# Two-bank X chain with joined high/low moving operands in the gate products, and five feed-forward rounds with a re-timed weight-sum schedule

A Trainium2 kernel in Tile, reviewed for correctness before it was run.

## The reference

~~~python
import math
import jax, jax.numpy as jnp
from jax import lax
import numpy as np
D_MODEL = 1024
BATCH = 1
SEQ = 512
DEPTH = 2
N_A = DEPTH // 2
N_B = DEPTH - N_A
CONV_W = 3
HEAD_DIM = 64
N_HEADS = D_MODEL // HEAD_DIM
N_KV_HEADS = 4
GROUP = N_HEADS // N_KV_HEADS
WINDOW = 128
BLOCK = 128
ROT_DIM = HEAD_DIM // 4
ROPE_THETA = 500000.0
D_FF = ((8 * D_MODEL // 3 + 255) // 256) * 256
EPS = 1e-6
NEG = -1e30
kernel_name = "yoco_shortconv_swa_sink_hybrid"
def rmsnorm(x, g):
    xf = x.astype(jnp.float32)
    r = lax.rsqrt(jnp.mean(xf * xf, axis=-1, keepdims=True) + EPS)
    return (xf * r).astype(x.dtype) * g
def rope_tables(seq_len, dtype):
    inv_freq = ROPE_THETA ** (-jnp.arange(0, ROT_DIM, 2, dtype=jnp.float32) / ROT_DIM)
    ang = jnp.arange(seq_len, dtype=jnp.float32)[:, None] * inv_freq[None, :]
    return jnp.cos(ang)[:, None, :].astype(dtype), jnp.sin(ang)[:, None, :].astype(dtype)
def partial_rotary(t, cos, sin):
    half = ROT_DIM // 2
    t1, t2, rest = t[..., :half], t[..., half:ROT_DIM], t[..., ROT_DIM:]
    return jnp.concatenate([t1 * cos - t2 * sin, t2 * cos + t1 * sin, rest], axis=-1)
def causal_depthwise_conv3(u, w):
    s = u.shape[1]
    up = jnp.pad(u, ((0, 0), (CONV_W - 1, 0), (0, 0)))
    return up[:, 0:s] * w[0] + up[:, 1:s + 1] * w[1] + up[:, 2:s + 2] * w[2]
def short_conv_mixer(h, w_in, conv_w, w_out):
    bcx = h @ w_in
    b_gate, c_gate, u = jnp.split(bcx, 3, axis=-1)
    y = b_gate * causal_depthwise_conv3(c_gate * u, conv_w)
    return y @ w_out
def swiglu(h, w_gate_up, w_down):
    g, u = jnp.split(h @ w_gate_up, 2, axis=-1)
    return (jax.nn.silu(g) * u) @ w_down
def sliding_window_sink_attention(q, k, v, sinks):
    bsz, s = q.shape[0], q.shape[1]
    nb = s // BLOCK
    qb = q.reshape(bsz, nb, BLOCK, N_KV_HEADS, GROUP, HEAD_DIM)
    def with_prev(t):
        tb = t.reshape(bsz, nb, BLOCK, N_KV_HEADS, HEAD_DIM)
        prev = jnp.concatenate([jnp.zeros_like(tb[:, :1]), tb[:, :-1]], axis=1)
        return jnp.concatenate([prev, tb], axis=2)
    kk, vv = with_prev(k), with_prev(v)
    scale = 1.0 / math.sqrt(HEAD_DIM)
    scores = jnp.einsum('bnqhgd,bnkhd->bnhgqk', qb, kk).astype(jnp.float32) * scale
    qi = jnp.arange(BLOCK)[:, None]
    kj = jnp.arange(2 * BLOCK)[None, :]
    diff = BLOCK + qi - kj
    band = (diff >= 0) & (diff < WINDOW)
    not_pad = (jnp.arange(nb)[:, None, None] > 0) | (kj[None] >= BLOCK)
    valid = band[None] & not_pad
    scores = jnp.where(valid[None, :, None, None], scores, NEG)
    sink = jnp.broadcast_to(
        sinks.astype(jnp.float32).reshape(N_KV_HEADS, GROUP)[None, None, :, :, None, None],
        scores.shape[:-1] + (1,))
    probs = jax.nn.softmax(jnp.concatenate([scores, sink], axis=-1), axis=-1)[..., :-1]
    out = jnp.einsum('bnhgqk,bnkhd->bnqhgd', probs.astype(v.dtype), vv)
    return out.reshape(bsz, s, N_HEADS * HEAD_DIM)
def setup_inputs(seed: int = 0) -> dict:
    key = jax.random.key(seed)
    ks = jax.random.split(key, 24)
    f32 = jnp.float32
    D, F = D_MODEL, D_FF
    QD = N_HEADS * HEAD_DIM
    KVD = N_KV_HEADS * HEAD_DIM
    def nrm(k, shape, fan_in):
        return jax.random.normal(k, shape, f32) * (fan_in ** -0.5)
    def gain(k, shape):
        return 1.0 + 0.05 * jax.random.normal(k, shape, f32)
    return {
        "x": jax.random.normal(ks[0], (BATCH, SEQ, D), f32),
        "a_pre_norm": gain(ks[1], (N_A, D)),
        "a_w_in": nrm(ks[2], (N_A, D, 3 * D), D),
        "a_conv_w": nrm(ks[3], (N_A, CONV_W, D), CONV_W),
        "a_w_out": nrm(ks[4], (N_A, D, D), D),
        "a_post_norm": gain(ks[5], (N_A, D)),
        "ffn_pre_norm": gain(ks[6], (DEPTH, D)),
        "ffn_w_gate_up": nrm(ks[7], (DEPTH, D, 2 * F), D),
        "ffn_w_down": nrm(ks[8], (DEPTH, F, D), F),
        "ffn_post_norm": gain(ks[9], (DEPTH, D)),
        "kv_norm": gain(ks[10], (D,)),
        "w_kv": nrm(ks[11], (D, 2 * KVD), D),
        "b_pre_norm": gain(ks[12], (N_B, D)),
        "b_w_q": nrm(ks[13], (N_B, D, QD), D),
        "b_sinks": 0.5 * jax.random.normal(ks[14], (N_B, N_HEADS), f32),
        "b_w_o": nrm(ks[15], (N_B, QD, D), QD),
        "b_post_norm": gain(ks[16], (N_B, D)),
    }
def reference(x, a_pre_norm, a_w_in, a_conv_w, a_w_out, a_post_norm,
              ffn_pre_norm, ffn_w_gate_up, ffn_w_down, ffn_post_norm,
              kv_norm, w_kv,
              b_pre_norm, b_w_q, b_sinks, b_w_o, b_post_norm):
    bsz, s, _ = x.shape
    cos, sin = rope_tables(s, x.dtype)
    h = x
    for l in range(DEPTH):
        if l < N_A:
            mix = short_conv_mixer(rmsnorm(h, a_pre_norm[l]), a_w_in[l], a_conv_w[l], a_w_out[l])
            h = h + rmsnorm(mix, a_post_norm[l])
        else:
            j = l - N_A
            if j == 0:
                kv = rmsnorm(h, kv_norm) @ w_kv
                k_sh, v_sh = jnp.split(kv, 2, axis=-1)
                k_sh = partial_rotary(k_sh.reshape(bsz, s, N_KV_HEADS, HEAD_DIM), cos, sin)
                v_sh = v_sh.reshape(bsz, s, N_KV_HEADS, HEAD_DIM)
            q = (rmsnorm(h, b_pre_norm[j]) @ b_w_q[j]).reshape(bsz, s, N_HEADS, HEAD_DIM)
            q = partial_rotary(q, cos, sin)
            attn = sliding_window_sink_attention(q, k_sh, v_sh, b_sinks[j]) @ b_w_o[j]
            h = h + rmsnorm(attn, b_post_norm[j])
        ff = swiglu(rmsnorm(h, ffn_pre_norm[l]), ffn_w_gate_up[l], ffn_w_down[l])
        h = h + rmsnorm(ff, ffn_post_norm[l])
    return h
_drawn_inputs = setup_inputs
def setup_inputs(seed=0):
    import zlib
    import numpy as np
    out = dict(_drawn_inputs(seed))
    spreads = {}
    factors = {'b_sinks': 5.944}
    for name, (base, spread) in spreads.items():
        noise = np.random.default_rng([zlib.crc32(name.encode()), seed]).standard_normal(out[name].shape)
        drawn = base * np.exp(spread * noise) if base else spread * noise
        out[name] = __import__('jax').numpy.asarray(drawn.astype(out[name].dtype))
    for name, factor in factors.items():
        out[name] = (out[name] * factor).astype(out[name].dtype)
    return out
~~~

## The kernel before

This version passed the check below.

Parts that the change does not touch are left out, as marked.

~~~python
from contextlib import ExitStack
import numpy as np
import concourse.bass as bass
import concourse.tile as tile
from concourse import mybir
from concourse._compat import with_exitstack
from concourse.masks import make_identity
F32 = mybir.dt.float32
F32R = mybir.dt.float32r
AF = mybir.ActivationFunctionType
ALU = mybir.AluOpType
PSUM = bass.MemoryType.PSUM
P = 128
D = 1024
S = 512
KT = D // P
F = 2816
NF = F // P
ROUNDS = [(0, 6), (6, 12), (12, 18), (18, 22)]
PLAIN = 2
ADDED = (1, 2, 3, 4, 5, 7)
BEGIN = {
    "c0": "g00", "c1": "g01", "c3": "g02", "c4": "d00", "c6": "g03", "o0": "g04", "o1": "d01",
    "0f1": "g05", "0p0": "g06", "0p1": "d02", "0p2": "g07", "0p3": "g08", "0p4": "g09",
    "a0": "g10", "a1": "g11", "a3": "g12", "a4": "d10", "a6": "g13", "a7": "g14", "a8": "d11",
    "1f0": "g15", "1f1": "g16", "1p0": "d12", "1p2": "g17", "1p3": "g18", "1p4": "g19",
}
CONV = (
    "c2 u2 b2 c3 u3 b3 c4 u4 b4 c5 u5 P1 P5 b5 P6 P3 c6 P7 P2 u6 P4 b6 w0 c7 u7 w1 b7 w2 w3"
)
LAST = (9, 7, 5, 3)
WARM = 9
LEAD = 2
LINE_LEAD = 3
EARLY_IN, REST_IN = 2, 0
ORDER = (
    "R- T0 g0 S0 O- T1 Q0 M0 Q1 Z0 P0 P1 S1 T2 L0 Q2 L1 G M1 E00 E01 T3 H- Q3 P2 P3 E10 E11 Z1 z0 K W0 L2 L3 A A A N0 W1 W2 N1 W3 g1 z1"
)
STEP = {
    "S": "scores", "M": "maxima", "E": "exponents", "N": "normalise", "T": "turn", "P": "high",
    "L": "low", "W": "weigh", "O": "out", "Q": "project", "R": "rotate", "H": "split",
    "G": "weights", "Z": "project", "z": "out",
}
N_SLOT, N_WIDE, N_RAW, N_W = 43, 14, 7, 4
EARLY = 4
HD = 64
NH = 16
NKV = 4
NB = 4
EPS = 1e-6
G_APRE, G_KV, G_BPRE = 0, 8, 16
G_FPRE = (24, 32)
G_CONV = 40
N_GAIN = 64
B_CONV, B_ATT, B_FFN = 0, 1, (2, 3)
@with_exitstack
def yoco_kernel(
    ctx: ExitStack,
    tc: tile.TileContext,
    xT: bass.AP,
    x: bass.AP,
    gains: bass.AP,
    behind: bass.AP,
    sinks: bass.AP,
    tables: bass.AP,
    w_in: bass.AP,
    w_ob: bass.AP,
    w_out: bass.AP,
    w_gu: bass.AP,
    w_gb: bass.AP,
    w_dn: bass.AP,
# ... lines 72 to 76 left out
):
    nc = tc.nc
    E = mybir.EngineType
    ALL = {E.PE, E.DVE, E.Activation, E.Pool}
    const = ctx.enter_context(tc.tile_pool(name="const", bufs=1))
    big = ctx.enter_context(tc.tile_pool(name="big", bufs=N_SLOT))
    wides = ctx.enter_context(tc.tile_pool(name="wides", bufs=N_WIDE))
    wraw = ctx.enter_context(tc.tile_pool(name="wraw", bufs=N_RAW))
    wsp = ctx.enter_context(tc.tile_pool(name="wsp", bufs=N_W))
    small = ctx.enter_context(tc.tile_pool(name="small", bufs=3))
    hbm = ctx.enter_context(tc.tile_pool(name="hbm", bufs=1, space=bass.MemoryType.DRAM))
    ps_mm = ctx.enter_context(tc.tile_pool(name="ps_mm", bufs=4, space=PSUM))
    ps_sc = ctx.enter_context(tc.tile_pool(name="ps_sc", bufs=2, space=PSUM))
    ps_pt = ctx.enter_context(tc.tile_pool(name="ps_pt", bufs=2, space=PSUM))
# ... lines 91 to 94 left out
    def slot(s, dt=F32, w=S):
        return big.tile([P, w], dt, tag="slot", name=name(s), padded_shape=[P, S])
    def wide(s, dt=F32):
        return wides.tile([P, D], dt, tag="wide", name=name(s))
    def halves(s, dt=F32):
        w = wide(s, dt)
        return w[:, :S], w[:, S:]
    turn = [0]
    def bank(s, pool=None):
# ... lines 104 to 106 left out
        return pool.tile([P, S], F32, tag="bank", name=name(s))
    gt = const.tile([P, N_GAIN], F32, name="gt")
    ident = const.tile([P, P], F32, name="ident")
    make_identity(nc, ident)
    ones = const.tile([P, P], F32, name="ones")
    nc.vector.memset(ones, 1.0)
    ones_r = const.tile([P, P], F32R, name="ones_r")
    nc.vector.memset(ones_r.bitcast(F32), 1.0)
    mhalf = const.tile([P, 4], F32, name="mhalf")
    nc.vector.memset(mhalf, -0.5)
    mask = const.tile([P, 2 * P], F32, name="mask")
    snk = const.tile([P, NH], F32, name="snk")
    nsnk = const.tile([P, NH], F32, name="nsnk")
    hs = [None] * NB
    kept = [hbm.tile([P, D], F32, name=f"kept{t}") for t in range(NB)]
    def g(col, k):
        return gt[:, col + k : col + k + 1]
    def fetch(src, n=D):
        raw = wraw.tile([P, D], F32, tag="raw", name=name("raw"))
# ... lines 126 to 136 left out
    def split_weights(src, raw=None, slots=False):
        if raw is None:
            raw = fetch(src)
        if slots:
            hi, lo = Two("whi", F32R), Two("wlo", F32R)
            for h in range(2):
                c = slice(h * S, (h + 1) * S)
                nc.scalar.activation(hi[:, c], raw[:, c], AF.Copy)
                nc.vector.tensor_tensor(out=lo[:, c], in0=raw[:, c], in1=hi[:, c].bitcast(F32),
                                        op=ALU.subtract)
            return hi, lo
        hi = wsp.tile([P, D], F32R, tag="whi", name=name("whi"))
        lo = wsp.tile([P, D], F32R, tag="wlo", name=name("wlo"))
        nc.scalar.activation(hi, raw, AF.Copy)
        nc.vector.tensor_tensor(out=lo, in0=raw, in1=hi.bitcast(F32), op=ALU.subtract)
        return hi, lo
    def mm3(out, whi, wlo, xhi, xlo, start, stop, **kw):
        nc.tensor.matmul(out, whi, xlo, start=start, stop=False, **kw)
        nc.tensor.matmul(out, whi, xhi, start=False, stop=False, **kw)
        nc.tensor.matmul(out, wlo, xhi, start=False, stop=stop, **kw)
    def project(ps, w, x, c0=0, c1=S):
        whi, wlo = w
        for k in range(KT):
            kk = slice(k * P, (k + 1) * P)
            mm3(ps[:, c0:c1], whi[:, kk], wlo[:, kk], x[k][0][:, c0:c1], x[k][1][:, c0:c1],
                k == 0, k == KT - 1)
    def unit(ps, t, ws, x, ks, n, k0=0, c0=0, c1=S):
# ... lines 164 to 171 left out
    first = [wraw.tile([P, D], F32, tag="raw", name=name("raw")) for _ in range(3)]
# ... lines 173 to 177 left out
    piece(nc.scalar, 0, 384, 768)
    nc.sync.dma_start(xt[1], xT[1])
    nc.sync.dma_start(xt[2], xT[2])
    piece(nc.sync, 0, 768, D)
    piece(nc.sync, 1, 0, S)
    nc.sync.dma_start(xt[3], xT[3])
    piece(nc.sync, 1, S, D)
    nc.sync.dma_start(xt[4], xT[4])
    piece(nc.sync, 2, 0, S)
    nc.sync.dma_start(xt[5], xT[5])
    piece(nc.sync, 2, S, D)
    nc.sync.dma_start(xt[6], xT[6])
    nc.sync.dma_start(xt[7], xT[7])
    later = [fetch(w_in[1, t]) for t in range(min(3, N_RAW - 3))]
    class Update:
        def __init__(self, mix, gain, gpres):
            self.mix, self.gpres, self.gain = mix, gpres, gain
            self.s, self.v, self.r = (
                small.tile([P, n], F32, tag=tag, name=name(tag))
                for tag, n in (("us", 12), ("uv", 8), ("ur", 8))
            )
            self.x = [[None] * KT for _ in gpres]
            self.xn, self.banks, self.parts = {}, {}, {}
            self.leaves = False
        def load(self, queue=nc.sync):
            self.G, self.junk = wide("G"), wide("junk")
            queue.dma_start(self.G, behind[self.gain].partition_broadcast(P))
        def take(self, t, half, ps):
            m = self.mix[t][:, half * S : (half + 1) * S]
            nc.vector.tensor_tensor(out=m, in0=ps, in1=m, op=ALU.add)
        def square_mix(self, t, half):
            m = self.mix[t][:, half * S : (half + 1) * S]
# ... lines 210 to 212 left out
        def take_quarter(self, t, c, ps):
            m = self.mix[t][:, S + c : S + c + 256]
            i = 2 * t
            if c:
                nc.vector.tensor_scalar(out=self.s[:, i : i + 1], in0=self.s[:, i : i + 1],
                                        scalar1=self.s[:, 8:9], scalar2=EPS, op0=ALU.add,
                                        op1=ALU.add)
            nc.vector.tensor_tensor(out=m, in0=ps[:, :256], in1=m, op=ALU.add)
            if not c:
                nc.scalar.activation(self.junk[:, S : S + 256], m, AF.Square, scale=1 / 32,
                                     accum_out=self.s[:, 8:9])
                return
            nc.vector.tensor_tensor_reduce(out=self.junk[:, S : S + 256], in0=m, in1=m,
                                           scale=1 / D, scalar=self.s[:, i : i + 1],
                                           op0=ALU.mult, op1=ALU.add,
                                           accum_out=self.v[:, t : t + 1])
            nc.gpsimd.tensor_tensor(out=self.r[:, t : t + 1], in0=self.v[:, t : t + 1],
# ... lines 230 to 234 left out
        def mean(self, t):
            nc.vector.tensor_scalar(
                out=self.v[:, t : t + 1], in0=self.s[:, 2 * t : 2 * t + 1],
                scalar1=self.s[:, 2 * t + 1 : 2 * t + 2], scalar2=EPS, op0=ALU.add, op1=ALU.add,
            )
            nc.gpsimd.tensor_tensor(out=self.r[:, t : t + 1], in0=self.v[:, t : t + 1],
                                    in1=mhalf[:, :1], op=ALU.pow)
        def update(self, t, c0=0, c1=D):
            c = slice(c0, c1)
            nc.vector.scalar_tensor_tensor(
                out=hs[t][:, c], in0=self.mix[t][:, c], scalar=self.r[:, t : t + 1],
                in1=hs[t][:, c], op0=ALU.mult, op1=ALU.add,
            )
            if self.leaves:
# ... lines 249 to 252 left out
        def mean2(self, t):
            i = 4 + t
            nc.vector.tensor_scalar(
                out=self.v[:, i : i + 1], in0=self.s[:, 8 + t : 9 + t], scalar1=EPS,
                scalar2=None, op0=ALU.add,
            )
            nc.gpsimd.tensor_tensor(out=self.r[:, i : i + 1], in0=self.v[:, i : i + 1],
                                    in1=mhalf[:, :1], op=ALU.pow)
        def norm(self, t):
            self.xn[t] = wide("xn")
            nc.scalar.activation(self.xn[t], hs[t], AF.Copy, scale=self.r[:, 4 + t : 5 + t])
        def turn(self, b, ts):
            hf = ts[0] // 2
            if (b, hf) not in self.banks:
                self.banks[b, hf] = bank("xt", (ps_pt, ps_sc)[b % 2])
            ps = self.banks[b, hf]
            for f in (b, b + 4):
                for t in ts:
                    c = (f // 4) * 256 + (t % 2) * P
                    nc.tensor.transpose(ps[:, c : c + P], self.xn[t][:, f * P : (f + 1) * P],
                                        ident)
        def split(self, n, f, hf):
            if self.x[n][f] is None:
                self.x[n][f] = (slot("xhi", F32R), slot("xlo", F32R))
            hi, lo = self.x[n][f]
            c = slice(hf * 256, (hf + 1) * 256)
            src = self.banks[f % 4, hf][:, (f // 4) * 256 : (f // 4 + 1) * 256]
            nc.scalar.activation(hi[:, c], src, AF.Copy, scale=g(self.gpres[n], f))
            nc.vector.scalar_tensor_tensor(
                out=lo[:, c], in0=src, scalar=g(self.gpres[n], f), in1=hi[:, c].bitcast(F32),
                op0=ALU.mult, op1=ALU.subtract,
            )
        def keep(self, b, hf, vector=False):
            for i in range(2):
                if (i, hf, b // 2) not in self.parts:
                    self.parts[i, hf, b // 2] = slot("part")
                out = self.parts[i, hf, b // 2][:, (b % 2) * 256 : (b % 2 + 1) * 256]
                src = self.banks[b, hf][:, i * 256 : (i + 1) * 256]
                gain = g(self.gpres[0], b + 4 * i)
                if vector:
                    nc.vector.tensor_scalar(out=out, in0=src, scalar1=gain, scalar2=None,
                                            op0=ALU.mult)
                else:
                    nc.scalar.activation(out, src, AF.Copy, scale=gain)
        def factors(self):
            x = self.x[0]
            made = {p: [] for p in range(1, 8)}
            for p, k0, c in ((1, 0, 0), (2, 4, 0), (3, 4, 256)):
                made[p] = [[a[:, c : c + 256] for a in x[k0 + k]] for k in range(4)]
            for j in range(2):
                q11, q21, q12, q22 = (self.parts[i, hf, j] for hf in range(2) for i in range(2))
                nc.vector.tensor_tensor(out=q11, in0=q11, in1=q12, op=ALU.subtract)
                nc.vector.tensor_tensor(out=q12, in0=q22, in1=q12, op=ALU.subtract)
                nc.vector.scalar_tensor_tensor(out=q22, in0=q22, scalar=-1.0, in1=q11,
                                               op0=ALU.mult, op1=ALU.subtract)
                nc.vector.scalar_tensor_tensor(out=q21, in0=q22, scalar=-1.0, in1=q21,
                                               op0=ALU.mult, op1=ALU.subtract)
                for p, q in ((6, q22), (5, q11), (7, q12), (4, q21)):
                    hi, lo = halves("xt", F32R)
                    nc.scalar.activation(hi, q, AF.Copy)
                    nc.vector.tensor_tensor(out=lo, in0=q, in1=hi.bitcast(F32),
                                            op=ALU.subtract)
                    made[p] += [[a[:, c : c + 256] for a in (hi, lo)] for c in (0, 256)]
            return made
    class Ahead:
        def __init__(self, srcs):
            self.srcs, self.raws, self.ready = list(srcs), [], []
            self.fetch(2)
        def fetch(self, n):
            for _ in range(n):
                if self.srcs:
                    self.raws.append(fetch(self.srcs.pop(0)))
        def slots(self):
            self.ready.append(split_weights(None, self.raws.pop(0), True))
            self.fetch(1)
        def hi(self):
            raw = self.raws.pop(0)
            hi = wsp.tile([P, D], F32R, tag="whi", name=name("whi"))
            lo = wsp.tile([P, D], F32R, tag="wlo", name=name("wlo"))
            nc.scalar.activation(hi, raw, AF.Copy)
            self.begun = raw, hi, lo
        def lo(self):
            raw, hi, lo = self.begun
            nc.vector.tensor_tensor(out=lo, in0=raw, in1=hi.bitcast(F32), op=ALU.subtract)
            self.ready.append((hi, lo))
            self.fetch(1)
        def one(self):
            self.hi()
            self.lo()
    class Raw:
        def __init__(self, *srcs):
            self.srcs = srcs
            self.widths = [s.shape[0] * S if len(s.shape) == 3 else D for s in srcs]
            self.n = sum(self.widths)
        def fetch(self):
            self.tile, c = wraw.tile([P, D], F32, tag="raw", name=name("raw")), 0
            for src, n in zip(self.srcs, self.widths):
                dst = self.tile[:, c : c + n]
                if len(src.shape) == 3:
                    src, dst = (src.rearrange("k p c -> p k c"),
                                dst.rearrange("p (k c) -> p k c", c=S))
                nc.sync.dma_start(dst, src)
                c += n
    class Job:
        alone = slots = False
        begun = None
        def __init__(self, raws, run, then=None, make=None):
            self.raws, self.run, self.then, self.make = raws, run, then, make
        def add(self):
            if self.make:
                raw = self.raws[0].tile
                nc.vector.tensor_tensor(out=raw, in0=raw, in1=self.raws[1].tile, op=ALU.add)
        def prepare(self):
            if not self.raws:
# ... lines 367 to 369 left out
            if self.slots:
                self.w = split_weights(None, raw, True)
                return
            hi = wsp.tile([P, D], F32R, tag="whi", name=name("whi"))
            lo = wsp.tile([P, D], F32R, tag="wlo", name=name("wlo"))
            self.begun = nc.scalar.activation(hi[:, :n], raw, AF.Copy)
            nc.vector.tensor_tensor(out=lo[:, :n], in0=raw, in1=hi[:, :n].bitcast(F32),
                                    op=ALU.subtract)
            self.w = hi, lo
    def in_line(jobs, late, paced=True):
        raws = []
        for j, job in enumerate(jobs):
# ... lines 382 to 386 left out
        def prepare(j):
            if 0 <= j < len(jobs):
                jobs[j].prepare()
            while n[0] < len(raws) and (n[0] < N_RAW or raws[n[0] - N_RAW].last <= j):
                raws[n[0]].fetch()
                n[0] += 1
            if j + 1 < len(jobs):
                jobs[j + 1].add()
        for j in range(-1, LINE_LEAD):
            prepare(j)
        late = late()
        for j, job in enumerate(jobs):
            if job.run:
                job.run(job)
            prepare(j + LINE_LEAD)
            if paced and j + LINE_LEAD < len(jobs):
                issue(1 + len(issues) // 6, jobs[j + LINE_LEAD].begun)
            for _ in range(1 if paced else max(len(late) - 1, 1)):
                if late and not job.alone:
                    late.pop(0)()
            late += job.then() or [] if job.then else []
    class Sums:
        def __init__(self, blocks, shape, every=True):
            self.blocks = blocks
            n = 4 if every else 2
            self.sums = [hbm.tile(shape, F32, name=name("hsum")) for _ in range(n)]
            a, b, c, d = blocks
            ab, ac, *rest = self.sums
            self.steps = [[(ab, a, None), (ac, a, None)], [(ab, b, ALU.add), (ac, c, ALU.add)]]
            if every:
                abc, abcd = rest
                self.steps[0] += [(abc, c, None), (abcd, d, None)]
                self.steps += [[(abc, ab, ALU.add)], [(abcd, abc, ALU.add)]]
        def step(self):
            issues.extend(self.steps.pop(0))
    issues = []
    def issue(n, behind=None):
        for dst, src, op in issues[:n]:
            if len(dst.shape) == 3:
                dst, src = (t.rearrange("k (a b) c -> (k a) (b c)", b=4) for t in (dst, src))
            else:
                dst, src = (t.rearrange("(a b) c -> a (b c)", b=2) for t in (dst, src))
            kw = {} if op is None else {"accum_op": op}
            made = tc.keep_in_program_order(
                nc.gpsimd.dma_start(dst, src, max_dma_last_dim=4 * 4 * S, **kw))
            if behind is not None:
                tc.add_manual_dep(
                    made.ins, behind.ins.name, mybir.DependencyInfo(
                        mybir.DependencyClass.Sync, mybir.DependencyReason.DATA),
                    reason="pace")
        del issues[:n]
    sums_of = {}
    for l in range(2):
        for q in range((NF - PLAIN) // 2):
            sums_of[f"g{l}{q}"] = Sums([w_gb[l, q, b] for b in (2, 3, 0, 1)], [P, D],
                                        q not in ADDED)
        for rd, (f0, f1) in enumerate(ROUNDS[:-1]):
            k = slice(f0 // 2, f1 // 2)
            sums_of[f"d{l}{rd}"] = Sums([w_dn[l, b, k] for b in (1, 0, 2, 3)],
                                        [(f1 - f0) // 2, P, S])
    summing = []
    def sum_on(at):
# ... lines 449 to 454 left out
    def pair_sums(gr, to):
# ... lines 456 to 464 left out
        def first():
            nc.scalar.activation(h, a11, AF.Copy)
            nc.vector.tensor_tensor(out=lo, in0=a11, in1=h.bitcast(F32), op=ALU.subtract)
        def add(p, q, u, v, w):
            nc.vector.tensor_tensor(out=p, in0=u, in1=v, op=ALU.subtract)
            nc.vector.scalar_tensor_tensor(out=q, in0=p if w is a11 else s2, scalar=-1.0,
# ... lines 471 to 518 left out
    cols = small.tile([P, 4], F32, tag="cols", name=name("cols"))
    ws = [[wsp.tile([P, D], F32R, tag=tag, name=name(tag)) for tag in ("whi", "wlo")]
# ... lines 521 to 523 left out
    sums = small.tile([P, 4], F32, tag="sums", name=name("sums"))
# ... lines 525 to 528 left out
    with tc.manual_schedule(engines=ALL):
        warm = small.tile([P, 1], F32, tag="warm", name=name("warm"))
# ... lines 531 to 546 left out
        FIRST = {0: [(0, 0, P), (0, P, 384)], 1: [(0, 384, 768)], 2: [(0, 768, D), (1, 0, S)],
# ... lines 548 to 575 left out
        v = small.tile([P, 4], F32, tag="v", name=name("v"))
# ... lines 577 to 594 left out
    def conv(f, pc=None, pu=None, pb=None):
# ... lines 596 to 631 left out
        return first, second, taps, third, end
    def conv_jobs(f, pools):
        pss, steps_of = [], []
        def run(i):
# ... lines 636 to 662 left out
    with tc.manual_schedule(engines=ALL):
# ... lines 664 to 680 left out
        }
        pools = {"p": ps_pt, "m": ps_mm, "s": ps_sc}
        for f, of in zip(range(2, KT), ("ppm", "mmm", "ssp", "mmp", "mms", "spm")):
            for c, job in zip("cub", conv_jobs(f, [pools[p] for p in of])):
                line[f"{c}{f}"] = job
        for n in range(4):
            line[f"w{n}"] = closing = Job([Raw(w_out[n // 2, n % 2])], None)
            closing.slots = True
        in_line([line[n] for n in CONV.split()], late, False)
        ws = [line[f"w{n}"].w for n in range(4)]
    def tile_done(res, t, square=True):
        if t > 0:
            res.mean2(t - 1)
# ... lines 694 to 701 left out
    def close(ws, x, k0, res, ahead, then=None, each=2):
        n = len(x) - k0
        def part(ps, t, half, ks):
            unit(ps, t, ws[len(ws) // 2 * half :], x, ks, n, k0)
        begun = [bank("pmix", ps_mm) for _ in range(2)]
        for half in range(2):
            part(begun[half], 0, half, range(n - 1))
            for _ in range(each if half == 0 or each > 1 else 0):
                ahead.one()
        for t in range(NB):
            for half in range(2):
# ... lines 713 to 715 left out
                else:
                    ps = bank("pmix", ps_mm)
                    if (t, half) == (NB - 1, 1):
                        part(ps, t, half, range(2))
# ... lines 720 to 732 left out
            if t < NB - 1:
                tile_done(res, t, square=t < NB - 2)
            if t == 0 and then:
                then()
    def last_tile(res, pieces, ahead=None):
        def some(i):
            for n, *f in pieces[i]:
                if n == "keep":
                    res.keep(f[0], 0, f[1])
                elif n == "weights":
                    ahead.slots()
                else:
# ... lines 745 to 758 left out
    def project_first(pss, ws, x, then):
        for hf in range(2):
            c = slice(hf * 256, (hf + 1) * 256)
            for ks in ((0, 1), *((k,) for k in range(2, KT))):
                for ps, (whi, wlo) in zip(pss, ws):
                    for k in ks:
                        kk = slice(k * P, (k + 1) * P)
                        mm3(ps[:, c], whi[:, kk], wlo[:, kk],
                            x[k][0][:, c], x[k][1][:, c], k == 0, k == KT - 1)
                for k in ks:
                    then(hf, k)
    def first_weights(l):
        return ([w_gu[l, f, j] for f in range(2) for j in range(2)]
                + [w_gb[l, 0, b] for b in range(2)])
    sum_on("o0")
    issue(len(issues))
    ahead = Ahead(first_weights(0))
    with tc.manual_schedule(engines=ALL):
        def sums_on():
            sum_on("o1")
            issue(len(issues))
        close(ws, ys, 0, res, ahead, sums_on)
    def ffn(l, before, ahead, gain, gpres, following):
        xs = before.x[0]
        pair = []
        def gate_pair(pg, pu):
            if not pair:
                pair.append(wide("gr"))
            j = len(pair) - 1
            pair.append(None)
            gr = pair[0][:, j * S : (j + 1) * S]
            nc.scalar.activation(gr, pg, AF.Silu)
            nc.vector.tensor_tensor(out=gr, in0=pu, in1=gr, op=ALU.mult)
            if j == 0:
                return
            gr = pair[0]
            pair.clear()
            return pair_sums(gr, acts[0])
        def gate_jobs(q, factors, out, to, then):
            sums = sums_of[f"g{l}{q}"]
            a21, a22, a11, a12 = (Raw(b) for b in sums.blocks)
            s1, s3, *rest = (Raw(b) for b in sums.sums)
            raws = {1: [a11], 2: [a12], 5: [s1], 7: [s3], 4: [a22]}
            if rest:
                raws[6], raws[3] = ([r] for r in rest)
            else:
                raws[6], raws[3] = [a11, s1], [a12, a11]
            chain = {1: "X", 6: "X", 7: "X", 4: "X", 5: "Z", 3: "Z", 2: "Y"}
            pools = {"X": ps_mm, "Y": ps_pt, "Z": ps_sc}
            split = {}
            if q == 0:
                pools = {"X": ps_sc, "Y": ps_pt, "Z": ps_mm}
                raws[1], raws[2] = [], []
                split = {1: ahead.ready[4], 2: ahead.ready[5]}
            banks, kept = {}, []
            def take(p):
                x, y, z = (banks.get(c) for c in "XYZ")
                st, u, gr = kept
                g0, g1 = (gr.rearrange("p (e h c) -> p e h c", e=2, h=2)[:, :, h]
                          for h in range(2))
                def tiles(a):
                    return a.rearrange("p (e c) -> p e c", e=2)
                if p in (1, 6):
                    nc.scalar.activation(st, x, AF.Copy)
                elif p == 2:
                    nc.vector.tensor_tensor(out=g0, in0=tiles(y), in1=tiles(st), op=ALU.add)
                elif p == 5:
                    nc.scalar.activation(u, z, AF.Copy)
                elif p == 7:
                    nc.vector.tensor_tensor(out=u, in0=x, in1=u, op=ALU.add)
                elif p == 3:
                    nc.vector.tensor_tensor(out=g1, in0=tiles(z), in1=tiles(st), op=ALU.add)
                else:
                    for g, m in ((g0, x), (g1, u)):
                        nc.vector.scalar_tensor_tensor(out=g, in0=tiles(m), scalar=-1.0, in1=g,
                                                       op0=ALU.mult, op1=ALU.mult)
            def run(p):
                def products(job):
                    if not kept:
                        kept.extend([slot("st"), slot("st"), wide("gr")])
                    whi, wlo = split[p] if p in split else job.w
                    c = chain[p]
                    opened = c not in banks
                    if opened:
                        banks[c] = bank("g" + c.lower(), pools[c])
                    for e in range(2):
                        for k in range(4):
                            kk = slice(e * S + k * P, e * S + (k + 1) * P)
                            mm3(banks[c][:, e * 256 : (e + 1) * 256], whi[:, kk], wlo[:, kk],
                                *factors[p][k], opened and e == k == 0,
                                e == 1 and k == 3 and p in (2, 3, 4), skip_group_check=True)
                    take(p)
                return products
            def gate():
                nc.scalar.activation(kept[2], kept[2], AF.Silu)
            def end():
                late = out(kept[2], to)
                then()
                return late
            return [Job(raws[p], run(p), {3: gate, 4: end}.get(p), len(raws[p]) > 1)
                    for p in (1, 2, 6, 5, 7, 3, 4)]
        def pair_acts(gr, to):
            for c in (0, S):
                hi, lo = slot("ahi", F32R), slot("alo", F32R)
                nc.scalar.activation(hi, gr[:, c : c + S], AF.Copy)
                nc.vector.tensor_tensor(out=lo, in0=gr[:, c : c + S], in1=hi.bitcast(F32),
                                        op=ALU.subtract)
                to.append((hi, lo))
        def down_jobs(kps, acts, first, sums, then):
            cs = [range(i, min(i + 2, len(kps))) for i in range(0, len(kps), 2)]
            b12, b11, b22, b21 = sums.blocks
            t1, t3, t2, t4 = sums.sums
            factor = {1: b11, 5: t1, 6: t2, 3: b22, 7: t3, 2: b21, 4: t4}
            if len(cs) == 1:
                order = [[(p, 0)] for p in (1, 5, 6, 3, 7, 2, 4)]
            else:
                order = [[(1, 0)], [(5, 0)], [(1, 1), (5, 1)], [(6, 0)], [(3, 0)],
                         [(6, 1), (3, 1)], [(7, 0)], [(2, 0)], [(7, 1), (2, 1)], [(4, 0)],
                         [(4, 1)]]
            product = seven(acts, len(kps), mix, first)
            def run(parts):
                def products(job):
                    at = 0
                    for p, c in parts:
                        product(p, cs[c], *(w[:, at : at + S * len(cs[c])] for w in job.w))
                        at += S * len(cs[c])
                return products
            jobs = [Job([Raw(*(factor[p][cs[c][0] : cs[c][-1] + 1] for p, c in parts))],
                        run(parts)) for parts in order]
            jobs[-1].then = then
            for job in jobs[: None if len(cs) == 1 else -6]:
                job.alone = True
            return jobs
        acts = [[] for _ in ROUNDS]
        mix = [None] * NB
        pss = [bank("pgu", ps_mm) for _ in range(4)]
        with tc.manual_schedule(engines=ALL):
            last_tile(before, [
                [(0, 4)], [(0, 5), ("keep", 0, False), ("weights",)],
                [], [("keep", 1, True), (0, 6), (0, 7), ("keep", 3, True)],
                [("keep", 2, False), ("weights",)]], ahead)
            def then(hf, k):
                if hf == 0 and k in (5, 6):
                    for b in ((0, 1), (2, 3))[k - 5]:
                        before.turn(b, (2,))
                if hf == 0 and k == 6:
                    for b in range(4):
                        before.turn(b, (3,))
                    for f in range(KT):
                        before.split(0, f, 1)
                    for b in range(4):
                        before.keep(b, 1)
                if hf == 1 and k == 1:
                    factors.update(before.factors())
                if hf == 1 and k == 3:
                    sum_on(f"{l}f0")
            factors = {}
            project_first(pss, ahead.ready[:4], xs, then)
            def late():
                parts = [gate_pair(*pss[i : i + 2]) for i in (0, 2)][1]
                sum_on(f"{l}f1")
                return parts
            jobs, behind_one = [], []
            for rd, (f0, f1) in enumerate(ROUNDS):
                last = rd == len(ROUNDS) - 1
                for f in range(max(f0, PLAIN), f1, 2):
                    q = (f - PLAIN) // 2
                    jobs += gate_jobs(q, factors, pair_acts if last else pair_sums, acts[rd],
                                      lambda q=q: sum_on(f"{l}p{q}"))
                    if behind_one and not (last and f < f1 - 2):
                        jobs += behind_one.pop()
                if last:
                    break
                down = down_jobs(range(f0 // 2, f1 // 2), acts[rd], rd == 0,
                                 sums_of[f"d{l}{rd}"],
                                 lambda rd=rd: sum_on(f"{l}s{rd}"))
                behind_one.append(down)
            n = f1 - f0
            def weights(half, j):
                return w_dn[l, half : 4 - half : 3 - 2 * half, f0 // 2 + j]
            closing = [Job([Raw(weights(half, j))], None) for half in range(2) for j in range(2)]
            for at, job in zip(LAST, closing):
                job.slots = True
                jobs.insert(len(jobs) - at, job)
            in_line(jobs, late)
# ... lines 944 to 947 left out
        for t in range(NB):
            hs[t] = wide("h")
            nc.sync.dma_start(hs[t], kept[t])
        ws = [job.w for job in closing]
# ... lines 952 to 956 left out
        with tc.manual_schedule(engines=ALL):
            for t in range(NB):
                for half in range(2):
                    if (t, half) == (NB - 1, 1):
                        for c in (0, 256):
                            ps = bank("pmix")
                            unit(ps[:, :256], t, ws[2:], acts[-1], range(n), n, 0, c, c + 256)
                            res.take_quarter(t, c, ps)
# ... lines 965 to 967 left out
                    else:
                        ps = bank("pmix")
                        unit(ps, t, ws[2 * half :], acts[-1], range(n), n)
                        res.take(t, half, ps)
# ... lines 972 to 1031 left out
    class Heads:
# ... lines 1033 to 1052 left out
        def maxima(self, half):
            pss = self.pss[half]
            nm = small.tile([P, 2, 2], F32, tag="nm", name=name("nm"))
# ... lines 1056 to 1066 left out
        def exponents(self, half, i):
            pe, nm = self.pe[half], self.nm[half]
            if i == 0:
                se = small.tile([P, 2, 2], F32, tag="se", name=name("se"))
                rs = small.tile([P, 2, 2], F32, tag="rs", name=name("rs"))
# ... lines 1072 to 1083 left out
        def normalise(self, half):
# ... lines 1085 to 1087 left out
            rd = small.tile([P, 2, 2], F32, tag="rd", name=name("rd"))
# ... lines 1089 to 1315 left out
def kernel(**inputs):
# ... lines 1317 to 1320 left out
    for n, a in _lay_out(**inputs).items():
        arrays[f"in_{n}_dram"] = a
        args.append(nc.dram_tensor(f"in_{n}_dram", a.shape, mybir.dt.from_np(a.dtype),
                                   kind="ExternalInput").ap())
    args.append(nc.dram_tensor("out_0_dram", (NB, P, D), F32, kind="ExternalOutput").ap())
# ... lines 1326 to 1330 left out
~~~

## The change

The change cuts tensor-engine work in the seven-product gate and up projections. For products 6, 7 and 4 the high weight part multiplies the high and low activation halves in one 512-column matmul, so the X chain gets one PSUM bank per output half, and the two column halves are added on evacuation. The feed-forward is also cut into five rounds, so most down-projection blocks hold two pairs and fit a single chunk. The background sums of weight blocks start at new points to match.

~~~diff
--- before.py
+++ after.py
@@ -15,16 +15,16 @@
 S = 512
 KT = D // P
 F = 2816
 NF = F // P
-ROUNDS = [(0, 6), (6, 12), (12, 18), (18, 22)]
+ROUNDS = [(0, 6), (6, 10), (10, 14), (14, 18), (18, 22)]
 PLAIN = 2
 ADDED = (1, 2, 3, 4, 5, 7)
 BEGIN = {
     "c0": "g00", "c1": "g01", "c3": "g02", "c4": "d00", "c6": "g03", "o0": "g04", "o1": "d01",
-    "0f1": "g05", "0p0": "g06", "0p1": "d02", "0p2": "g07", "0p3": "g08", "0p4": "g09",
+    "0f1": "g05", "0p0": "g06", "0p1": "d02", "0p2": "g07", "0p3": "g08", "0s1": "g09", "0p5": "d03",
     "a0": "g10", "a1": "g11", "a3": "g12", "a4": "d10", "a6": "g13", "a7": "g14", "a8": "d11",
-    "1f0": "g15", "1f1": "g16", "1p0": "d12", "1p2": "g17", "1p3": "g18", "1p4": "g19",
+    "1f0": "g15", "1f1": "g16", "1p0": "d12", "1p2": "g17", "1p3": "g18", "1s1": "g19", "1p5": "d13",
 }
 CONV = (
     "c2 u2 b2 c3 u3 b3 c4 u4 b4 c5 u5 P1 P5 b5 P6 P3 c6 P7 P2 u6 P4 b6 w0 c7 u7 w1 b7 w2 w3"
 )
@@ -307,13 +307,16 @@
                                                op0=ALU.mult, op1=ALU.subtract)
                 nc.vector.scalar_tensor_tensor(out=q21, in0=q22, scalar=-1.0, in1=q21,
                                                op0=ALU.mult, op1=ALU.subtract)
                 for p, q in ((6, q22), (5, q11), (7, q12), (4, q21)):
-                    hi, lo = halves("xt", F32R)
+                    two = wide("xt", F32R)
+                    hi, lo = two[:, :S], two[:, S:]
+                    two = two.rearrange("p (i c) -> p i c", i=2)
                     nc.scalar.activation(hi, q, AF.Copy)
                     nc.vector.tensor_tensor(out=lo, in0=q, in1=hi.bitcast(F32),
                                             op=ALU.subtract)
-                    made[p] += [[a[:, c : c + 256] for a in (hi, lo)] for c in (0, 256)]
+                    made[p] += [[hi[:, c : c + 256], lo[:, c : c + 256], two[:, :, c : c + 256]]
+                                for c in (0, 256)]
             return made
     class Ahead:
         def __init__(self, srcs):
             self.srcs, self.raws, self.ready = list(srcs), [], []
@@ -810,27 +813,36 @@
                 pools = {"X": ps_sc, "Y": ps_pt, "Z": ps_mm}
                 raws[1], raws[2] = [], []
                 split = {1: ahead.ready[4], 2: ahead.ready[5]}
             banks, kept = {}, []
+            def tiles(a):
+                return a.rearrange("p (e c) -> p e c", e=2)
             def take(p):
                 x, y, z = (banks.get(c) for c in "XYZ")
                 st, u, gr = kept
                 g0, g1 = (gr.rearrange("p (e h c) -> p e h c", e=2, h=2)[:, :, h]
                           for h in range(2))
-                def tiles(a):
-                    return a.rearrange("p (e c) -> p e c", e=2)
-                if p in (1, 6):
-                    nc.scalar.activation(st, x, AF.Copy)
-                elif p == 2:
-                    nc.vector.tensor_tensor(out=g0, in0=tiles(y), in1=tiles(st), op=ALU.add)
+                def add(out, a, b):
+                    nc.vector.tensor_tensor(out=out, in0=a, in1=b, op=ALU.add)
+                if p == 2:
+                    add(g0, tiles(y), tiles(st))
                 elif p == 5:
                     nc.scalar.activation(u, z, AF.Copy)
-                elif p == 7:
-                    nc.vector.tensor_tensor(out=u, in0=x, in1=u, op=ALU.add)
                 elif p == 3:
-                    nc.vector.tensor_tensor(out=g1, in0=tiles(z), in1=tiles(st), op=ALU.add)
+                    add(g1, tiles(z), tiles(st))
                 else:
-                    for g, m in ((g0, x), (g1, u)):
+                    for e in range(2):
+                        a, b = x[e][:, :256], x[e][:, 256:]
+                        ste, ue = (v[:, e * 256 : (e + 1) * 256] for v in (st, u))
+                        if p == 7:
+                            add(ue, a, ue)
+                            add(ue, b, ue)
+                            continue
+                        nc.scalar.activation(ste, a, AF.Copy)
+                        if p != 1:
+                            add(ste, b, ste)
+                if p == 4:
+                    for g, m in ((g0, st), (g1, u)):
                         nc.vector.scalar_tensor_tensor(out=g, in0=tiles(m), scalar=-1.0, in1=g,
                                                        op0=ALU.mult, op1=ALU.mult)
             def run(p):
                 def products(job):
@@ -839,15 +851,26 @@
                     whi, wlo = split[p] if p in split else job.w
                     c = chain[p]
                     opened = c not in banks
                     if opened:
-                        banks[c] = bank("g" + c.lower(), pools[c])
+                        banks[c] = ([bank("gx", pools[c]) for _ in range(2)] if c == "X"
+                                    else bank("g" + c.lower(), pools[c]))
                     for e in range(2):
                         for k in range(4):
                             kk = slice(e * S + k * P, e * S + (k + 1) * P)
-                            mm3(banks[c][:, e * 256 : (e + 1) * 256], whi[:, kk], wlo[:, kk],
-                                *factors[p][k], opened and e == k == 0,
-                                e == 1 and k == 3 and p in (2, 3, 4), skip_group_check=True)
+                            xhi, xlo, *xboth = factors[p][k]
+                            kw = {"skip_group_check": True}
+                            if c == "X" and xboth:
+                                nc.tensor.matmul(banks[c][e], whi[:, kk], xboth[0], start=False,
+                                                 stop=False, **kw)
+                                nc.tensor.matmul(banks[c][e][:, :256], wlo[:, kk], xhi,
+                                                 start=False, stop=k == 3 and p == 4, **kw)
+                                continue
+                            out = (banks[c][e][:, :256] if c == "X"
+                                   else banks[c][:, e * 256 : (e + 1) * 256])
+                            mm3(out, whi[:, kk], wlo[:, kk], xhi, xlo,
+                                opened and k == 0 and (c == "X" or e == 0),
+                                e == 1 and k == 3 and p in (2, 3), **kw)
                     take(p)
                 return products
             def gate():
                 nc.scalar.activation(kept[2], kept[2], AF.Silu)
~~~

## The check

The check is the build for the chip, then a run in the instruction-level simulator with its race detector on. The run must end, and the outputs must be finite and agree with the reference within bounds. The ways it can end:

A. it passes
B. a data race: two accesses to the same memory (SBUF, PSUM or DRAM) that nothing orders, a PSUM bank conflict among them
C. a semaphore race: a wait that different increments can meet, or an increment or clear that is not ordered with a wait and can change what the wait sees
D. deadlock or hang: instructions wait on each other for ever, whether the build finds the cycle, the simulator stops, or the run times out
E. NaN or inf turns up in an output or on the way
F. wrong values: finite, but they differ from the reference by more than the check allows
G. a read of memory that was never written or still holds another tile's data, or an access out of bounds
H. the build refuses the kernel: no space, an operand or instruction that the hardware rules do not allow, or a check of the builder such as low-precision accumulation
I. the chip stops the program with an error

## The review, before the run

**X chain in PSUM.** This is the riskiest new mechanism.
- Each bank's chain opens with product 1 on columns 0:256, with start from `opened and k == 0 and (c == "X" or e == 0)`. `opened` is computed once, so both banks get a start.
- The PSUM page of the Trainium skill says a start clears the written bits of the whole 2 KiB bank. Product 6's first 512-wide matmul with `start=False` therefore adds in columns 0:256 and overwrites in 256:512.
- The old code relied on the same rule, since its e=1 half never had a start of its own.
- `wlo` times `xhi` goes only to `[:, :256]`, so a + b is the full three-term product.

**Evacuation.**
- Product 1 reads only `a`, because `b` is still unwritten; `if p != 1` guards this.
- After 6, `st` = M1+M6. After 7, `u` gains `a` and then `b`. Product 3 reads `st` before product 4 overwrites it.
- Product 4 negates and multiplies `st` and `u`. Every vector op has at most one PSUM input.
- The scalar copy of `a` and the vector add of `b` share a bank, but the add needs `ste`, so they are ordered.

**Operands.**
- Factors for 1, 2 and 3 keep two entries, so `xboth` is empty and they use `mm3`. Product 5 has three entries but is in chain Z, so it also uses `mm3`.
- `two[:, :, c : c + 256]` is [128, 2, 256] against a [128, 512] output. The element order agrees (high first, then low), and 512 columns fit one bank. Whether the builder accepts different ranks on output and moving side is not shown.

**Bank counts.**
- X takes 2 of 4 in `ps_mm`; Y and Z take one each.
- For q=0, X takes both `ps_sc` banks. Their earlier users are the odd `turn` banks, and `split` and `keep` read those in `then(0, 6)`, earlier in program order.
- The four `pss` banks are read by `late()` before any job runs.

**Job order.** It becomes q0 q1 q2 down0 q3 q4 down1 q5 q6 down2 q7 q8 q9 down3.
- Down0 keeps 11 jobs; the others take 7, all `alone`.
- From q3 on, a pair's deferred steps then run in the next gate's seven jobs. q5's run in q6 before down2, and q7's run in q8 before down3. The old order gave q4's pair the same seven jobs before down1, so seven are enough.

**Weight sums.** A late sum would let a fetch read unwritten DRAM.
- All of d00–d03, d10–d13 and g00–g19 are in `BEGIN`.
- Assuming each `sum_on` call advances every open sum by one step, g09 steps at s1, p5, p6, s2 and d03 at p5, p6, s2, p7.
- Queue length is about 5 after s1, 7 after p5 and 3 after p6. Each following block has seven `issue` calls of one or more, so it drains.
- The fetch for q9's product 6 needs `raws[n[0] - N_RAW]` prepared, which is q8's product 6. That happens at the last job of q7, well after p6. `abcd` is fetched after q8's product 5, more than a full gate after s2.
- d02 finishes stepping at p3 and is read around q6. d01 finishes at p0, well before down1.

**Raw tiles.** Down1 after q4 needs its third raw at job 9. The raw seven earlier (`a11`) is last used at job 5, so it is available in time.

**Slots.**
- `LAST` now places the first closing job before q9's product 3 and the second before down3.
- If each pair takes about seven slots, the count is 8 (x[4..7]) + 2 + 14 + 4 + 8 = 36 of 43. x[0..3] are already released by q9's product 1.
- By the last closing job the x slots are gone and the count is near 40.
- Wides stay at 8 factors + 4 `mix` + 2 `gr` = 14.

**Least trusted.** The hidden bodies of `seven` and `pair_sums` with two pairs and `first` false, the slot count around the moved closing jobs, and the rank mismatch in the joined matmul. The one-chunk branch in `down_jobs` existed but no earlier round reached it. The conv line orders its products P1 P5 P6 P3 P7 P2 P4, the same as that branch.

**Numerics.** High and low sums are added in fp32 at evacuation, so only rounding order changes.

Chances: A 76%, B 2%, C 1%, D 7%, E 1%, F 4%, G 3%, H 6%, I 0%.

Forecast: A

## The result

The version passed the check. It also gave the right result on a Trainium2 chip.

## An earlier try

An earlier version of this change was refused by the build:

~~~text
AssertionError: tensor_tensor: in0 and in1 cannot both be in PSUM; an instruction reads at most one non-scalar input from PSUM (copy one to SBUF first)
  line 403, in in_line: job.run(job)
  line 873, in products: take(p)
  line 842, in take: add(ste, a, b)
  line 825, in add: nc.vector.tensor_tensor(out=out, in0=a, in1=b, op=ALU.add)
~~~

From that version to this one:

~~~diff
--- before.py
+++ after.py
@@ -827,25 +827,25 @@
                     add(g0, tiles(y), tiles(st))
                 elif p == 5:
                     nc.scalar.activation(u, z, AF.Copy)
                 elif p == 3:
                     add(g1, tiles(z), tiles(st))
                 else:
                     for e in range(2):
                         a, b = x[e][:, :256], x[e][:, 256:]
                         ste, ue = (v[:, e * 256 : (e + 1) * 256] for v in (st, u))
-                        if p == 1:
-                            nc.scalar.activation(ste, a, AF.Copy)
-                        elif p == 7:
+                        if p == 7:
                             add(ue, a, ue)
                             add(ue, b, ue)
-                        else:
-                            add(ste, a, b)
+                            continue
+                        nc.scalar.activation(ste, a, AF.Copy)
+                        if p != 1:
+                            add(ste, b, ste)
                 if p == 4:
                     for g, m in ((g0, st), (g1, u)):
                         nc.vector.scalar_tensor_tensor(out=g, in0=tiles(m), scalar=-1.0, in1=g,
                                                        op0=ALU.mult, op1=ALU.mult)
             def run(p):
                 def products(job):
                     if not kept:
                         kept.extend([slot("st"), slot("st"), wide("gr")])
                     whi, wlo = split[p] if p in split else job.w
~~~

## Which parts matter

Each of these was run through the same check:

- the change without its part at lines 24 to 26 (from `"0f1": "g05", "0p0": "g06", "0p1": "d02", "0p2": "g07", "0p3": "g08", `) of the kernel before: produced NaN or inf ("NonfiniteError: hsum_51_172 has 131072 nan elements, 100%")
- the change without its part at lines 843 to 849 (from `banks[c] = bank("g" + c.lower(), pools[c])`) of the kernel before: was refused by the build ("IndexError: too many indices for AP: access pattern is 1-dimensional, but 2 were indexed /   line 955, in ffn: in_line(jobs, late) /   line 403, in in_line: job.run(job)")

## Why

**Reading both halves of an X bank.** The earlier try decides this point. It had `add(ste, a, b)` with `a` and `b` both slices of the X bank, and the builder refused it because in0 and in1 were both in PSUM. The final code copies first, `nc.scalar.activation(ste, a, AF.Copy)`, then adds `add(ste, b, ste)`, so each vector instruction has at most one PSUM input. Product 7, which has the same form in both versions, keeps to that limit with `add(ue, a, ue)` and `add(ue, b, ue)`. The add reads the `ste` that the copy wrote, so that data dependence orders the two readers of the bank.

**A list of banks, in step with the evacuation.** With the part from `banks[c] = bank(...)` left out, the build stopped with an IndexError: `x[e]` on a single bank is one-dimensional, and `[:, :256]` gives two indices. This shows that `take` and `products` must change together. It says nothing about the arithmetic.

**Written bits.** Product 1 opens both banks through `opened and k == 0 and (c == "X" or e == 0)`. The PSUM page of the Trainium skill says that a start clears the bits of the whole 2 KiB bank for the quadrants written. Product 1 writes columns 0:256 of each bank, so columns 256:512 are left with clear bits. Product 6's first 512-column matmul with `start=False` then adds on the left and overwrites on the right. Had the old condition `e == k == 0` been kept, bank 1 would have had no start and could have added onto stale data (not run). Had `if p != 1` been missing, product 1 would have read `b` before any write (not run).

**The value of `st`.** The job order is 1, 2, 6, 5, 7, 3, 4. Product 2 reads `st` while it holds product 1. Product 6 replaces it, product 3 reads that, and only product 4 replaces it again, before the closing `scalar_tensor_tensor` reads it. One copy of `st` is therefore enough.

**The joined operand.** `two[:, :, c : c + 256]` gives the high 256 columns and then the low 256, against a 512-column output. `wlo` times `xhi` is added to `[:, :256]`, so `a` plus `b` is the same three terms as `mm3`. The build accepted the [P, 2, 256] operand beside the [P, 512] output.

**The weight sums.** Five rounds mean that `ROUNDS[:-1]` creates `d03` and `d13`, and `down_jobs` fetches their `sums.sums`. The new `BEGIN` names them at `0p5` and `1p5`. With the old table kept, neither name occurs, and the run ended in NaN: `hsum_51_172 has 131072 nan elements, 100%`. A sum that is never begun is never written, and the simulator fills such memory with NaN.

131072 elements fit a two-pair down sum (2 × 128 × 512) and also a gate sum (128 × 1024). The element count alone does not settle which tile it was.

**What stays open.** The left-out run restored the whole table, so it does not show whether moving `g09` and `g19` was itself needed. How much slack the pass leaves in slots and in the sum schedule is not shown.

## On a chip

This version also gave the right result on a Trainium2 chip; how often it was run there and at what speed is not shown. That the simulator's written-bits rule is the chip's rests on the PSUM page, whose rule of one bit per quadrant and column is not strained here, since the X outputs span all 128 partitions.

## The review in hindsight

The forecast was right. Three steps carried it. The first read the start condition for both X banks against the whole-bank clearing rule and found that product 6 "adds in columns 0:256 and overwrites in 256:512". The second was "Every vector op has at most one PSUM input", the rule on which the earlier try had failed. The third checked that "All of d00–d03, d10–d13 and g00–g19 are in `BEGIN`"; the run with the old table, which names neither `d03` nor `d13`, ended in NaN.

The review left one question open that the pass now answers: the builder takes a three-dimensional moving operand beside a two-dimensional output.

The assumption that "each `sum_on` call advances every open sum by one step" was marked as such. The slot count likewise began with "If each pair takes about seven slots". Both concern lines that are not printed; the pass is consistent with them but does not prove the exact numbers.

## What to carry to other kernels

When an accumulator is split into parts that are added on evacuation, check that each add has at most one PSUM input; the build refused the version that had two. Check that each new bank gets its own start, and that no column is read before its first product. When a list that creates buffers grows, check that every table that schedules their filling names the new entries; here the old table ended in NaN.
